# A change to a kernel

A Trainium2 kernel in Tile. Each change is traced through the code before it is run; then its result is given, and at the end why.

## The inputs

From the reference program:

~~~python
D_MODEL = 1024
BATCH = 1
SEQ = 512
DEPTH = 1
DA_HEADS = 4
DA_QK_DIM = 64
DA_V_DIM = 2 * DA_QK_DIM
SB_HEADS = 8
SB_DIM = 64
DIL_PAIRS = ((128, 1), (512, 4), (2048, 16))
DIL_GROUPS = len(DIL_PAIRS)
DIL_HEADS_PER_GROUP = 4
DIL_HEADS = DIL_GROUPS * DIL_HEADS_PER_GROUP
DIL_DIM = 128
N_BRANCHES = 3
Q_BLOCK = 128
D_FF = 4 * D_MODEL
PLE_DIM = 256
REL_BUCKETS = 32
REL_MAX_DIST = 2048
BIAS_HEADS = DA_HEADS + DIL_HEADS
DEEPNORM_ALPHA = (2 * DEPTH) ** 0.25
DEEPNORM_BETA = (8 * DEPTH) ** -0.25
LN_EPS = 1e-5
RMS_EPS = 1e-5
IN_SIZES = (
    DA_HEADS * 2 * DA_QK_DIM, DA_HEADS * 2 * DA_QK_DIM, DA_HEADS * DA_V_DIM,
    SB_HEADS * SB_DIM, SB_HEADS * SB_DIM, SB_HEADS * SB_DIM,
    DIL_HEADS * DIL_DIM, DIL_HEADS * DIL_DIM, DIL_HEADS * DIL_DIM,
    N_BRANCHES * D_MODEL,
)
VALUE_SLOTS = (2, 5, 8)
IN_COLS = sum(IN_SIZES)
DA_OUT = DA_HEADS * DA_V_DIM
SB_OUT = SB_HEADS * SB_DIM
DIL_OUT = DIL_HEADS_PER_GROUP * DIL_DIM
def setup_inputs(seed: int = 0) -> dict:
    key = jax.random.key(seed)
    ks = jax.random.split(key, 20)
    f32 = jnp.float32
    nrm = lambda k, shape, s: jax.random.normal(k, shape, f32) * s
    col_scale = jnp.concatenate([jnp.full((s,), DEEPNORM_BETA if idx in VALUE_SLOTS else 1.0, f32)
                                 for idx, s in enumerate(IN_SIZES)])
    return {
        "x": nrm(ks[0], (BATCH, SEQ, D_MODEL), 1.0),
        "p": nrm(ks[1], (DEPTH, BATCH, SEQ, PLE_DIM), 1.0),
        "w_in": nrm(ks[2], (DEPTH, D_MODEL, IN_COLS), D_MODEL ** -0.5) * col_scale,
        "da_lambda": nrm(ks[3], (DEPTH, 4, DA_QK_DIM), 0.1),
        "da_norm": 1.0 + nrm(ks[4], (DEPTH, DA_V_DIM), 0.02),
        "w_branch_da": nrm(ks[5], (DEPTH, DA_OUT, D_MODEL), DA_OUT ** -0.5),
        "w_branch_sb": nrm(ks[6], (DEPTH, SB_OUT, D_MODEL), SB_OUT ** -0.5),
        "w_branch_dil": nrm(ks[7], (DEPTH, DIL_OUT, D_MODEL), DIL_OUT ** -0.5),
        "w_out": nrm(ks[8], (DEPTH, D_MODEL, D_MODEL), D_MODEL ** -0.5 * DEEPNORM_BETA),
        "ln1_g": 1.0 + nrm(ks[9], (DEPTH, D_MODEL), 0.02),
        "ln1_b": nrm(ks[10], (DEPTH, D_MODEL), 0.02),
        "w_up": nrm(ks[11], (DEPTH, D_MODEL, D_FF), D_MODEL ** -0.5),
        "w_down": nrm(ks[12], (DEPTH, D_FF, D_MODEL), D_FF ** -0.5 * DEEPNORM_BETA),
        "w_ple_gate": nrm(ks[13], (DEPTH, D_MODEL, D_MODEL), D_MODEL ** -0.5),
        "w_ple": nrm(ks[14], (DEPTH, PLE_DIM, D_MODEL), PLE_DIM ** -0.5 * DEEPNORM_BETA),
        "ln2_g": 1.0 + nrm(ks[15], (DEPTH, D_MODEL), 0.02),
        "ln2_b": nrm(ks[16], (DEPTH, D_MODEL), 0.02),
        "rel_bias": nrm(ks[17], (REL_BUCKETS, BIAS_HEADS), 0.3),
    }
def setup_inputs(seed=0):
    import zlib
    import numpy as np
    out = dict(_drawn_inputs(seed))
    spreads = {}
    factors = {'da_lambda': 8.0,
     'da_norm': 22.946,
     'ln1_g': 2.783,
     'ln1_b': 2.817,
     'ln2_g': 8.232,
     'ln2_b': 8.189,
     'w_branch_dil': 3.966}
    for name, (base, spread) in spreads.items():
        noise = np.random.default_rng([zlib.crc32(name.encode()), seed]).standard_normal(out[name].shape)
        drawn = base * np.exp(spread * noise) if base else spread * noise
        out[name] = __import__('jax').numpy.asarray(drawn.astype(out[name].dtype))
    for name, factor in factors.items():
        out[name] = (out[name] * factor).astype(out[name].dtype)
    return out
~~~

## The kernel

This version passes the check below. Parts that the changes do not touch are left out, as marked.

~~~python
import math
from collections import deque
from contextlib import ExitStack
import numpy as np
import concourse.bass as bass
from concourse import mybir
from concourse.masks import make_identity
F32 = mybir.dt.float32
F32R = mybir.dt.float32r
BF16 = mybir.dt.bfloat16
AF = mybir.ActivationFunctionType
OP = mybir.AluOpType
# ... lines 13 to 24 left out
for _n, _s in (("da_q", 512), ("da_k", 512), ("da_v", 512), ("sb_q", 512), ("sb_k", 512),
               ("sb_v", 512), ("dl_q", 1536), ("dl_k", 1536), ("dl_v", 1536), ("gate", 3072)):
# ... lines 27 to 42 left out
def trunk(tc, a, out):
    nc = tc.nc
    es = ExitStack()
    with es:
        big = es.enter_context(tc.tile_pool(name="big", bufs=64))
        ring = es.enter_context(tc.tile_pool(name="ring", bufs=1))
        one = es.enter_context(tc.tile_pool(name="one", bufs=1))
# ... lines 50 to 56 stand in the diff
            return f"{s}_{uid[0]}"
        def slot(name, dt=F32):
            return big.tile([P, 512], dt, name=nm(name), tag="s", bufs=NSLOT)
        def small(name, n):
            return one.tile([P, n], F32, name=nm(name), tag=f"sm{n}", bufs=12 if n < 8 else 8)
        def mm_bank():
            return psum.tile([P, 512], F32, name=nm("mm"), tag="mm", bufs=2)
        def at_bank():
            return psum.tile([P, 512], F32, name=nm("at"), tag="at", bufs=6)
# ... lines 66 to 76 left out
        def split_psum(ps, name, scale=1.0):
            h = slot(name + "h", F32R)
            lo = slot(name + "l", F32R)
            nc.scalar.activation(h, ps, AF.Copy, scale=scale)
            nc.vector.scalar_tensor_tensor(lo, ps, scale, h.bitcast(F32), op0=OP.mult, op1=OP.subtract)
            return h, lo
        def sub_hi(o, ps, sc, hi):
            nc.vector.scalar_tensor_tensor(o, ps, sc, hi.bitcast(F32), op0=OP.mult, op1=OP.subtract)
        A, B = slice(0, 64), slice(64, 128)
        def evac_stacked(ps, name, sc):
            ta, tb = slot(name + "a", F32R), slot(name + "b", F32R)
            nc.scalar.activation(ta[A], ps[A], AF.Copy, scale=sc)
            nc.scalar.activation(tb[B], ps[B], AF.Copy, scale=sc)
# ... lines 90 to 92 left out
        def evac_twice(ps, name, sc):
            ta, tb = slot(name + "a", F32R), slot(name + "b", F32R)
            la, lb = slot(name + "la", F32R), slot(name + "lb", F32R)
            nc.scalar.activation(ta[A], ps[A], AF.Copy, scale=sc)
            nc.scalar.activation(tb[B], ps[B], AF.Copy, scale=sc)
# ... lines 98 to 100 left out
            nc.vector.tensor_copy(la[B], la[A].bitcast(F32))
            nc.scalar.copy(tb[A], tb[B].bitcast(F32))
            nc.vector.tensor_copy(lb[A], lb[B].bitcast(F32))
            return (ta, la), (tb, lb)
        def mm_pair(ps, st, tw, side, cs, cm, start, stop):
# ... lines 106 to 112 stand in the diff
        def load(src, w, own=False):
# ... lines 114 to 122 stand in the diff
                    copies.append((x[o], q[i]))
            for o, i in ((0, 1), (2, 3)):
                for q, x in zip(quads, t):
                    sums.append((x[o], q[i]))
            for o in (1, 3):
                for x in t:
                    sums.append((x[o], x[o // 2][:, :]))
            return [{1: q[0], 2: q[2], 3: q[3], 4: x[3], 5: x[0], 6: x[1], 7: x[2]} for q, x in zip(quads, t)]
# ... lines 131 to 152 stand in the diff
            return chunk_of(load(src, w))
        def fill():
            while st["dma"] < len(loads):
                s = loads[st["dma"]]
                while any(t is s["src"] for t, _ in sums):
                    add()
                if not s["own"]:
                    if len(placed) >= RAW and placed[-RAW]["uses"]:
                        break
                    placed.append(s)
                if s["own"]:
                    s["raw"] = slot("rawx")[:, :s["w"]]
                else:
                    r = ring.tile([P, 1024], F32, name=nm("raw"), tag="raw", bufs=RAW)
                    s["raw"] = r[:, :s["w"]]
                if 0 < st["dma"] < ORDERED:
                    with tc.issue_after(st["load"]):
                        i = nc.sync.dma_start(s["raw"], s["src"])
                else:
                    i = nc.sync.dma_start(s["raw"], s["src"])
                st["load"] = getattr(i, "ins", i)
                if st["dma"] == AHEAD:
                    tc.add_manual_dep(st["load"], st["warm"].name, mybir.DependencyInfo(
# ... lines 176 to 178 left out
        def issue_split():
            with ExitStack() as ties:
                for i in tie:
                    ties.enter_context(tc.issue_after(i))
                split_next()
# ... lines 184 to 189 stand in the diff
                parts = [(h[:, :w], lo[:, :w], 0, w)]
                c["h"], c["l"] = parts[0][:2]
            else:
                parts = c["dst"]
            for h, lo, a0, a1 in parts:
                raw = c["from"]["raw"][:, a0:a1]
                i = nc.vector.tensor_copy(h, raw) if c.get("dve") else nc.scalar.copy(h, raw)
                st["cast"] = getattr(i, "ins", i)
                casts.append(st["cast"])
                i = nc.vector.tensor_sub(lo, raw, h.bitcast(F32))
                st["low"] = getattr(i, "ins", i)
            c["from"]["uses"] -= 1
            st["split"] += 1
        def pump(limit, most=2):
            n = 0
            while n < most and st["split"] < len(chunks) and st["split"] < limit + RING:
# ... lines 206 to 210 left out
        def item(cs, mm, ev, need=None, bank=None, size=4):
            items.append({"c": cs, "mm": mm, "ev": ev, "need": need, "bank": bank, "size": size})
# ... lines 213 to 217 left out
        def x_chunk(k):
            c = chunk_of(load(xt[:, k, :], 512, True))
# ... lines 220 to 223 left out
        scale = {"da_q": 0.125, "sb_q": 0.125, "dl_q": 128.0 ** -0.5}
        def t_item(nt, name, j):
            w = a["wt"][nt - 2]
            cs = [chunk(w.rearrange("p k m -> p (k m)"), 1024)]
            def mm(ps):
                c = cs[0]
# ... lines 230 to 234 left out
            item(cs, mm, t_evac(name, j))
        def t_evac(name, j):
            def ev(ps):
                sc = scale.get(name, 1.0)
                if name in ("sb_k", "da_q"):
                    T[name, j] = evac_stacked(ps, name, sc)
                elif name in ("sb_q", "da_k"):
                    T[name, j] = evac_twice(ps, name, sc)
                else:
# ... lines 244 to 249 left out
                    if name == "dl_q":
                        nc.scalar.activation(o, i, AF.Copy, scale=sc)
# ... lines 252 to 254 left out
            return ev
        def first_item():
            w = a["w0"].rearrange("p k m -> p (k m)")
            cs = {}
            for k in range(8):
                x_chunk(k)
                if k in (0, 1, 2, 4, 6):
                    n = 256 if k < 2 else 512
                    c = chunk_of(load(w[:, 256 * k:256 * k + n], n, True))
                    c["dve"] = k == 0
                    for i in range(n // 256):
                        cs[k + i] = (c, 256 * i)
            def mm(ps):
                for k in range(8):
                    c, o = cs[k]
                    for i, (m, x) in enumerate((("h", xh), ("h", xl), ("l", xh))):
# ... lines 271 to 273 left out
            def ev(ps):
                for t in range(2):
                    t_evac(*order[t][1:])(ps[t])
            item([cs[k][0] for k in (0, 1, 2, 4, 6)], mm, ev, bank=lambda: (at_bank(), at_bank()))
        def v_items(nv, name, g):
            cs = [chunk(a["wv"][nv, c].rearrange("p k n -> p (k n)"), 1024) for c in range(4)]
            for tt in range(4):
                def mm(ps, tt=tt):
                    for k in range(8):
                        c = cs[k // 2]
# ... lines 284 to 293 left out
                def ev(ps, tt=tt):
                    if name == "sb_v":
                        v = [slot(name, F32R).rearrange("p (h two d) -> p h two d", two=2, d=64) for _ in range(2)]
# ... lines 297 to 306 left out
                item(cs if tt == 3 else [], mm, ev, need=cs)
# ... lines 308 to 317 left out
        oT = {}
        oTs = {}
        merged = {}
        at = {}
        def hook(n, f):
            at.setdefault(n, []).append(f)
        B0, B1 = slice(0, 256), slice(256, 512)
        XS = (6, 7, 3)
        cut = {}
        def quarters(bh, bl):
            ops = {}
            for p, k0, t in ((1, 0, B0), (2, 4, B0), (4, 4, B1), (5, 0, B1)):
                ops[p] = [[(b[:, k0:k0 + 4, t], 0, 4)] for b in (bh, bl)]
            for p in XS:
                ops[p] = [[(slot("xs", F32R).rearrange("p (k t) -> p k t", k=2), 2 * i, 2 * i + 2) for i in range(2)]
                          for _ in range(2)]
# ... lines 334 to 346 stand in the diff
                    if p in (1, 6, 7, 4):
                        return chain["X", r]
                    if two and p in (5, 3):
                        return chain["Y", r]
# ... lines 351 to 353 left out
                def mm(ps):
                    q = slice(r * P, r * P + P)
                    for k in range(4):
                        c = cs[k // 2]
# ... lines 358 to 364 left out
                def ev(ps):
# ... lines 366 to 371 left out
                    elif p == 2:
# ... lines 373 to 375 left out
                    elif p == 7:
# ... lines 377 to 379 left out
                    elif p == 3:
                        t = cut.pop((6, r))
                        if two:
                            nc.vector.tensor_sub(t, ps, t)
                        else:
                            nc.vector.tensor_add(t, ps, t)
# ... lines 386 to 395 stand in the diff
        gate_t = {}
        def gate_fin(i):
            def fin(tt, half, src):
                t = src
                if (tt, half) in ((2, 0), (3, 0)):
                    t = slot("gt")
                    nc.scalar.copy(t, src)
                gate_t[i, tt, half] = t
            return fin
        x_ops = {}
# ... lines 406 to 411 left out
        def x_sum(p, kp):
            a11, a21, a12, a22 = [xq[kp, i] for i in (1, 5, 2, 4)]
            src = {5: a22, 6: a22, 7: a11, 3: a12}[p]
            o, i, j = {5: (OP.subtract, a21, a22), 6: (OP.subtract, a22, a11), 7: (OP.subtract, a11, a21),
                       3: (OP.add, a12, a22)}[p]
            if p == 5:
                if not x_ops:
                    x_ops.update(quarters(xhT, xlT))
                h, lo = [b[:, 2 * kp:2 * kp + 2, B1] for b in (xhT, xlT)]
            else:
                h, lo = [part[kp][0] for part in x_ops[p]]
            nc.vector.tensor_tensor(src, i, j, op=o)
# ... lines 424 to 434 stand in the diff
                hook(gates_at + 2 * n + kp, lambda kp=kp, p=p: x_sum(p, kp))
        def branch(i, by_row):
# ... lines 437 to 449 stand in the diff
                nc.scalar.activation(t, t, AF.Sigmoid)
            for n, (tt, half) in enumerate(todo):
                key = i, tt, half
                hook(b0 + n - 1 if i or n else b0, lambda key=key: sig(key))
                for c in range(2):
                    if cs[half, c] is None:
                        cs[half, c] = chunk(a["wb"][i, half, c].rearrange("p k n -> p (k n)"), 1024)
                need = [cs[half, c] for c in range(2)]
                def mm(ps, tt=tt, need=need):
                    q = slice(tt * P, tt * P + P)
                    for k in range(4):
                        c = need[k // 2]
                        s = slice((k % 2) * 512, (k % 2) * 512 + 512)
                        h, lo = oTs[4 * i + k]
                        nc.tensor.matmul(ps, h[:, q], c["h"][:, s], start=k == 0, stop=False)
                        nc.tensor.matmul(ps, h[:, q], c["l"][:, s], start=False, stop=False)
                        nc.tensor.matmul(ps, lo[:, q], c["h"][:, s], start=False, stop=k == 3)
                def ev(ps, tt=tt, half=half, key=key):
                    g = gate_t.pop(key)
                    nc.vector.tensor_mul(g, g, ps)
                    if (tt, half) not in merged:
                        merged[tt, half] = g
                        return
                    nc.vector.tensor_add(merged[tt, half], merged[tt, half], g)
# ... lines 474 to 482 stand in the diff
        x1Tl = {}
        acc = {}
        lnc = {}
        def ln_consts(g, b):
            for n in (g, b):
                t = [slot(n) for _ in range(2)]
                for h in range(2):
                    src = a[n]
                    nc.sync.dma_start(t[h], bass.AP(tensor=src.tensor, offset=src.offset + 512 * h,
                                                      ap=[[0, P], [1, 512]]))
                lnc[n] = t
        def layer_norm(ts, g, b, fin):
# ... lines 495 to 500 left out
            nc.vector.tensor_scalar(r, mv[:, 1:2], EPS, None, op0=OP.add)
            nc.gpsimd.tensor_tensor(r, r, mhalf, OP.pow)
            for h in range(2):
                nc.vector.scalar_tensor_tensor(ts[h], ts[h], mv[:, 0:1], lnc[g][h], op0=OP.subtract, op1=OP.mult)
            for h in range(2):
                nc.vector.scalar_tensor_tensor(ts[h], ts[h], r, lnc[b][h], op0=OP.mult, op1=OP.add)
                fin(h, ts[h])
        def layer_norm_act(ts, sm, g, b, fin):
# ... lines 509 to 511 left out
            nc.vector.tensor_scalar(nmu, sm[:, 0:1], sm[:, 1:2], -1.0 / D, op0=OP.add, op1=OP.mult)
# ... lines 513 to 515 left out
            nc.vector.tensor_scalar(r, sq[:, 0:1], sq[:, 1:2], 1.0 / D, op0=OP.add, op1=OP.mult)
            nc.vector.tensor_scalar(r, r, EPS, None, op0=OP.add)
            nc.gpsimd.tensor_tensor(r, r, mhalf, OP.pow)
            for h in range(2):
                nc.vector.scalar_tensor_tensor(ts[h], ts[h], nmu, lnc[g][h], op0=OP.add, op1=OP.mult)
            def rest():
                for h in range(2):
                    nc.vector.scalar_tensor_tensor(ts[h], ts[h], r, lnc[b][h], op0=OP.mult, op1=OP.add)
# ... lines 524 to 532 left out
        def wout_items():
            for half in range(2):
                cs = [chunk(a["wo"][half, c].rearrange("p k n -> p (k n)"), 1024) for c in range(4)]
                for tt in range(4):
                    def mm(ps, tt=tt, cs=cs):
                        q = slice(tt * P, tt * P + P)
                        for k in range(8):
                            c = cs[k // 2]
# ... lines 541 to 547 left out
                    def ev(ps, tt=tt, half=half):
                        y = xn.pop((tt, half))
                        nc.vector.scalar_tensor_tensor(y, y, ALPHA, ps, op0=OP.mult, op1=OP.add)
                        x1[tt, half] = y
                        if half:
                            pending.append(ln1_gen(tt))
                    item(cs if tt == 3 else [], mm, ev, need=cs)
        def turn(tt):
# ... lines 556 to 559 left out
            for half in range(2):
                tp = at_bank()
                for b in range(4):
                    nc.tensor.transpose(tp[:, b * P:b * P + P], merged[tt, half][:, b * P:b * P + P], ident)
                t3 = tp.rearrange("p (k t) -> p k t", k=4)
# ... lines 565 to 569 left out
        def fold4(ops, tiles, tt):
# ... lines 571 to 574 left out
            def split_part(p, src):
                for (h, a0, a1), (lo, _, _) in zip(*ops[p]):
                    nc.scalar.copy(h[:, :, q], src[:, a0:a1, :])
                    nc.vector.tensor_sub(lo[:, :, q], src[:, a0:a1, :], h[:, :, q].bitcast(F32))
            tps = []
            for h in range(2):
                tp = at_bank()
                for b in range(4):
                    nc.tensor.transpose(tp[:, b * P:b * P + P], tiles[h][:, b * P:b * P + P], ident)
                tps.append(tp.rearrange("p (k t) -> p k t", k=4))
            def raw(i):
# ... lines 586 to 590 left out
            if tt < 2:
                split_part(1, tps[0])
                split_part(2, tps[1])
                raws[r] = [raw(0), raw(1)]
# ... lines 595 to 597 left out
            a22 = raw(1)
# ... lines 599 to 611 left out
        def ln1_gen(tt):
# ... lines 613 to 617 left out
            yield from fold4(x1_ops, [x1[tt, 0], x1[tt, 1]], tt)
        ple = {}
        def ple_items():
            cs = [chunk(a["wp"][half].rearrange("p k n -> p (k n)"), 1024) for half in range(2)]
            for half in range(2):
                for tt in range(4):
                    def mm(ps, tt=tt, half=half):
                        c = cs[half]
# ... lines 626 to 632 left out
                    def ev(ps, tt=tt, half=half):
# ... lines 634 to 636 left out
                    item([cs[half]] if tt == 3 else [], mm, ev, need=cs, size=1)
# ... lines 638 to 641 left out
        def wg_fin(tt, half, src):
            g = src if (tt, half) in ((0, 0), (1, 0)) else slot("sg2")
            nc.scalar.activation(g, src, AF.Sigmoid)
            gated.append((tt, half, g))
            while gated and gated[0][:2] in ple:
                use(*gated.popleft())
        def use(tt, half, g):
            nc.vector.tensor_mul(g, g, ple.pop((tt, half)))
            t = x1[tt, half]
            nc.vector.scalar_tensor_tensor(t, t, ALPHA, g, op0=OP.mult, op1=OP.add)
# ... lines 652 to 661 left out
        def mlp_items():
            nb = 7
            up_w, down_w = {}, {}
            def weights(b):
                q = [[a["wu"][b, i].rearrange("p j k m -> p (j k m)") for i in range(4)]]
                if b:
                    q.append([a["wd"][b - 1, i].rearrange("p k n -> p (k n)") for i in range(4)])
                w = totals(q)
                up_w[b] = w[0]
                if b:
                    down_w[b - 1] = w[1]
# ... lines 673 to 679 left out
            def squared(t, src):
                nc.scalar.activation(t, src, AF.Relu)
                nc.scalar.activation(t, t, AF.Square)
            def up_item(b, p):
                c = chunk(up_w[b][p], 1024)
                def bank():
# ... lines 686 to 688 left out
                def mm(ps):
# ... lines 690 to 699 left out
                def ev(ps):
# ... lines 701 to 710 left out
                    elif p == 7:
# ... lines 712 to 729 left out
            def jobs_of(b):
# ... lines 731 to 742 left out
                later.append(lambda: minus(5, a21, a22))
                later.append(lambda: minus(6, a11, l[5]))
                later.append(lambda: put(2, a12))
                later.append(lambda: put(5, l[5]))
                later.append(lambda: minus(7, a21, a11, a11))
                later.append(lambda: put(6, l[6]))
                later.append(lambda: minus(3, a12, l[6], a12))
                later.append(lambda: put(3, l[3]))
                later.append(lambda: put(7, l[7]))
                later.append(lambda: put(4, a22))
            def jobs(n):
                for _ in range(n):
                    if later:
                        later.popleft()()
            def down(b, p, r, c, free=(), njobs=0):
                last = b == nb - 1
                stays = p in (1, 6, 7)
                def bank():
# ... lines 761 to 763 left out
                def mm(ps):
# ... lines 765 to 775 left out
                def ev(ps):
# ... lines 777 to 785 left out
                    elif p == 6:
# ... lines 787 to 790 left out
                    elif p == 7:
# ... lines 792 to 794 left out
                item(list(free), mm, ev, need=[c], bank=bank if stays else None, size=1)
            def plain(cs, c2, c3, c4):
                sums, held = {}, []
                s6 = slot("bn6e")[:, :18].rearrange("p (a b) -> p a b", b=6)
                ends = [(0, slice(0, 512)), (1, slice(0, 256)), (1, slice(256, 512))]
                def part(tt, half, cc):
                    n = cc.stop - cc.start
                    r = tt % 2
                    p, cp = {(0, 0): (2, c2), (0, 1): (3, c3), (1, 0): (4, c4)}.get((tt // 2, half), (0, None))
                    def mm(ps):
# ... lines 805 to 813 left out
                        for i in range(4):
                            h, lo = left[nb, 11 + 10 * (tt // 2) + i % 2]
                            q = slice((i // 2) * 256 + r * P, (i // 2) * 256 + r * P + P)
                            c = cs[i % 2, half]
# ... lines 818 to 821 left out
                    def ev(ps):
                        t = acc[tt, half]
                        if tt < 3:
                            if not half:
                                sums[tt] = small("lsm", 2)
                            nc.vector.scalar_tensor_tensor(t, t, 1.0, ps, op0=OP.mult, op1=OP.add,
                                                           accum_out=sums[tt][:, half:half + 1])
                            if half:
# ... lines 830 to 832 left out
                                rest = layer_norm_act([acc[tt, 0], acc[tt, 1]], sums[tt], "ln2_g", "ln2_b", fin)
                                if tt == 2:
                                    held.append(rest)
# ... lines 836 to 846 left out
                    if (tt, half, cc) == (3, *ends[2]):
                        free = list(cs.values())
                    item(free, mm, ev, need=list(cs.values()) + ([cp] if p else []),
                         bank=at_bank if tt == 3 else None)
                def last_norm():
# ... lines 852 to 855 left out
                    nc.vector.tensor_scalar(r, mv[:, 1:2], EPS, None, op0=OP.add)
                    nc.gpsimd.tensor_tensor(r, r, mhalf, OP.pow)
                    for h in range(2):
                        nc.vector.scalar_tensor_tensor(ts[h], ts[h], mv[:, 0:1], lnc["ln2_g"][h], op0=OP.subtract,
                                                       op1=OP.mult)
                    for i, (h, cc) in enumerate(ends):
                        nc.vector.scalar_tensor_tensor(ts[h][:, cc], ts[h][:, cc], r, lnc["ln2_b"][h][:, cc],
                                                       op0=OP.mult, op1=OP.add)
# ... lines 864 to 874 left out
            def downs(b):
                w = down_w[b]
                c = {}
                def go(p, r):
                    if p not in c:
                        c[p] = chunk(w[p], 1024)
# ... lines 881 to 884 left out
                if b == nb - 1:
                    for p in (2, 3, 4):
                        c[p] = chunk(w[p], 1024)
                    return [c[p] for p in (2, 3, 4)]
            for b in range(nb + 1):
                weights(b)
# ... lines 891 to 899 left out
            plain({(i // 2, i % 2): chunk(wd[i].rearrange("p k n -> p (k n)"), 1024) for i in range(4)}, *c234)
            job_runner.append(jobs)
        wout_at = len(items)
        wout_items()
        gate_of_ple = seven(wg_w, x1_ops, wg_fin, True)
# ... lines 905 to 925 left out
        nc.gpsimd.affine_select(tri_f, ones_f, pattern=[[-1, P]], compare_op=OP.is_ge, fill=0.0,
                                base=0, channel_multiplier=1)
# ... lines 928 to 930 left out
        nc.gpsimd.affine_select(mask_f[:, 1, :], mask_f[:, 1, :], pattern=[[-1, P]], compare_op=OP.is_ge,
                                fill=0.0, base=0, channel_multiplier=1)
# ... lines 933 to 944 left out
        def rel_vec(cols, segs):
            for src, d0, n in segs:
                ps = at_bank()
                nc.tensor.matmul(ps[0:4, :n], rel[:, cols], src, start=True, stop=True)
# ... lines 949 to 952 left out
        def shifted(h0, n, m):
            ts = []
            per = 512 // m
            for i in range(0, n, per):
# ... lines 957 to 961 left out
                ts.append(t)
# ... lines 963 to 967 left out
                nc.vector.tensor_copy(f.rearrange("p (h m) -> p h m", m=m)[:, :, ::-1],
                                      t.rearrange("p (h m) -> p h m", m=m))
                outs += [f[:, m * e:m * e + m] for e in range(512 // m)]
            return outs
# ... lines 972 to 982 stand in the diff
            yield from rel_vec(slice(12, 16), [(oh[2][:33, 256:512], 0, 256)])
            tab_g0 = shifted(4, 4, 256)
            tab_g1 = shifted(8, 4, 128)
            tab_g2 = shifted(12, 4, 128)
# ... lines 987 to 995 left out
        lam = one.tile([P, 1], F32, name="lam")
        gcol = one.tile([P, 1], F32, name="gcol")
        fold = one.tile([P, P], F32, name="fold")
        foldT = one.tile([P, P], F32, name="foldT")
# ... lines 1000 to 1006 stand in the diff
            lams.append(lamt)
            nc.sync.dma_start(rel[0:32, :], a["rel"])
            nc.sync.dma_start(gcol, a["da_norm"])
            nc.sync.dma_start(fold, a["perm"][:, 0:P])
# ... lines 1011 to 1013 left out
        def make_lam():
            lamt = lams[0]
            lp = one.tile([P, 2], F32, name="lp")
            for i in range(2):
                nc.vector.scalar_tensor_tensor(lamt[:, 2 * i, :], lamt[:, 2 * i, :], 1.0, lamt[:, 2 * i + 1, :],
                                               op0=OP.mult, op1=OP.mult, accum_out=lp[:, i:i + 1])
            nc.scalar.activation(lp, lp, AF.Exp)
            nc.vector.tensor_sub(lam, lp[:, 0:1], lp[:, 1:2])
            nc.vector.tensor_scalar(lam, lam, LAM_INIT, -1.0, op0=OP.add, op1=OP.mult)
            nc.vector.tensor_scalar(gcol, gcol, 1.0 - LAM_INIT, None, op0=OP.mult)
        pTs = {}
        def load_pT():
            for k in range(2):
                raw, h, lo = slot("pT"), slot("pTh", F32R), slot("pTl", F32R)
                nc.sync.dma_start(raw, a["pT"][:, k, :])
                nc.scalar.copy(h, raw)
                nc.vector.tensor_sub(lo, raw, h.bitcast(F32))
                pTs[k] = (h, lo)
        def sb_head(hd):
            pr, side = hd // 2, hd % 2
# ... lines 1034 to 1037 left out
            bank = [at_bank() for _ in range(3)]
            for kb, bi, c0, n in reversed(blk):
                ps = bank[bi][:, c0:c0 + n]
# ... lines 1041 to 1050 left out
            for bi in (2, 1, 0):
                n = w[bi]
                ps = bank[bi][:, :n]
                e = slot("e")[:, :n]
                with ExitStack() as behind:
                    if hd == 0 and bi == 2:
                        behind.enter_context(tc.issue_after(st["cast"]))
                    nc.scalar.activation(e, ps, AF.Abs)
                nc.scalar.activation(e, e, AF.Exp, scale=-1.0)
                ln = nc.scalar.activation(e, e, AF.Ln, bias=1.0)
                nc.vector.scalar_tensor_tensor(e, ps, 0.0, e, op0=OP.max, op1=OP.add)
# ... lines 1062 to 1065 left out
                if hd == 0:
# ... lines 1067 to 1076 left out
                elif bi == 1:
# ... lines 1078 to 1085 left out
            for kb, bi, c0, n in reversed(blk):
                ps = bank[bi][:, c0:c0 + n]
                for hl in (sph, spl):
                    nc.tensor.matmul(ps, tri_r, hl[bi][:, c0:c0 + n], start=False, stop=False, skip_group_check=True)
                if kb < 3:
                    n2, hl = later[kb]
                    for t in hl:
                        nc.tensor.matmul(bank[bi][:, c0 + n - n2:c0 + n], ones_r, t, start=False, stop=False,
# ... lines 1094 to 1098 left out
                nc.scalar.activation(e, bank[bi][:, :n], AF.Exp)
# ... lines 1100 to 1109 left out
            for kb, bi, c0, n in blk:
                v = V["sb_v", 0, kb][hd // 4][:, hd % 4]
# ... lines 1112 to 1115 left out
            done = 4 + pr in oT
            if not done:
                oT[4 + pr] = slot("oT")
            t = slot("ot")
            nc.scalar.copy(t[A], po[B, :])
            nc.vector.tensor_add(oT[4 + pr][rs, :], po[A, :], t[A])
# ... lines 1122 to 1125 left out
        def da_block(hd, qb):
            while ("da_q", hd) not in T or ("da_k", hd) not in T:
# ... lines 1128 to 1131 left out
            for m in range(2):
                ps = at_bank()
                mm_pair(ps[:, :nk], T["da_q", hd], T["da_k", hd], m, slice(qb * P, qb * P + P), slice(0, nk),
                        True, True)
                t = slot("lg")[:, :n]
                nc.vector.tensor_tensor_reduce(out=t, in0=ps[:, :n], in1=tab_da[hd][:, 384 - 128 * qb:512],
                                               scale=1.0, scalar=-3.0e38, op0=OP.add, op1=OP.max,
                                               accum_out=mx[:, m:m + 1])
                lg.append(t)
            nc.vector.tensor_scalar(mx, mx, -1.0, None, op0=OP.mult)
# ... lines 1142 to 1146 left out
            nc.vector.tensor_scalar(lg[1], lg[1], r[:, 1:2], None, op0=OP.mult)
            nc.vector.scalar_tensor_tensor(lg[0], lg[0], r[:, 0:1], lg[1], op0=OP.mult, op1=OP.add)
            for _ in range(3):
                yield
            tp = at_bank()
            for b in range(qb + 1):
                nc.tensor.transpose(tp[:, b * P:b * P + P], lg[0][:, b * P:b * P + P], ident)
            wT = slot("wT")[:, :n]
            cp(wT, tp[:, :n])
# ... lines 1156 to 1159 left out
            if hd not in da_po:
                da_po[hd] = at_bank()
                da_left[hd] = 4
                da_ss[hd] = small("ms", 4)
            po = da_po[hd]
            qs = slice(qb * P, qb * P + P)
            for kb in range(qb + 1):
                nc.tensor.matmul(po[:, qs], wT[:, kb * P:kb * P + P], V["da_v", 0, kb][:, hd * P:hd * P + P],
                                 start=kb == 0, stop=kb == qb, skip_group_check=True)
            scr = one.tile([P, P], F32, name=nm("scr"), tag="scr", bufs=2)
            ss = da_ss[hd]
            nc.scalar.activation(scr, po[:, qs], AF.Square, accum_out=ss[:, qb:qb + 1])
            da_left[hd] -= 1
            if da_left[hd] == 0:
                yield
                nc.vector.tensor_scalar(ss, ss, 1.0 / P, EPS, op0=OP.mult, op1=OP.add)
                nc.gpsimd.tensor_tensor(ss, ss, mhalf.to_broadcast([P, 4]), OP.pow)
                on = slot("on")
                nc.vector.tensor_mul(on.rearrange("p (b d) -> p b d", b=4), po.rearrange("p (b d) -> p b d", b=4),
                                     ss.unsqueeze(2).to_broadcast([P, 4, P]))
                yield
                yield
# ... lines 1182 to 1191 stand in the diff
                yield
            q = [T["dl_q", 4 * g + hd] for g in range(3)]
            k = [T["dl_k", 4 * g + hd] for g in range(3)]
            stt = one.tile([P, 2, 8], F32, name=nm("st"), tag="st", bufs=4)
            L0 = [slot("L0"), slot("L0")]
# ... lines 1197 to 1199 left out
            for qb, (bi, c0, n) in enumerate(pos):
# ... lines 1201 to 1203 left out
            for qb, (bi, c0, n) in enumerate(pos):
                nc.vector.tensor_tensor_reduce(out=L0[bi][:, c0:c0 + n], in0=ps0[bi][:, c0:c0 + n],
                                               in1=tab_g0[hd][:, 256 - n:256], scale=1.0, scalar=-3.0e38,
                                               op0=OP.add, op1=OP.max, accum_out=stt[:, 0, 4 + qb:5 + qb])
            nm0 = small("nm", 8)
            nc.vector.tensor_scalar(nm0[:, 4:8], stt[:, 0, 4:8], -1.0, None, op0=OP.mult)
            for qb, (bi, c0, n) in enumerate(pos):
# ... lines 1211 to 1220 left out
            for c in range(4):
                s = slice(c * P, c * P + P)
                for g in range(2):
                    o = L12[c // 2][:, (c % 2) * 256 + g * P:(c % 2) * 256 + g * P + P]
                    tab = (tab_g1, tab_g2)[g][hd]
                    nc.vector.tensor_tensor_reduce(out=o, in0=ps12[g][:, s], in1=tab, scale=1.0,
                                                   scalar=-3.0e38 if g == 0 else ma[:, c:c + 1], op0=OP.add,
                                                   op1=OP.max,
                                                   accum_out=ma[:, c:c + 1] if g == 0 else stt[:, 0, c:c + 1])
            nc.vector.tensor_scalar(nm0[:, 0:4], stt[:, 0, 0:4], -1.0, None, op0=OP.mult)
# ... lines 1231 to 1248 left out
            nc.vector.tensor_reduce(oth[:, :, 0:4], sel[:, 0:32].rearrange("p (b a c) -> p a c b", b=4, a=2),
                                    axis=mybir.AxisListType.X, op=OP.add)
            nc.vector.tensor_reduce(oth[:, :, 4:8], sel[:, 32:64].rearrange("p (c a b) -> p a b c", c=4, a=2),
                                    axis=mybir.AxisListType.X, op=OP.add)
# ... lines 1253 to 1263 left out
            for qb, (bi, c0, n) in enumerate(pos):
                nc.vector.tensor_scalar(L0[bi][:, c0:c0 + n], L0[bi][:, c0:c0 + n], mxx[:, 4 + qb:5 + qb], None,
                                        op0=OP.mult)
            for c in range(4):
                o = L12[c // 2][:, (c % 2) * 256:(c % 2) * 256 + 256]
                nc.vector.tensor_scalar(o, o, mxx[:, c:c + 1], None, op0=OP.mult)
            yield
            src0 = {}
            for qb, (bi, c0, n) in enumerate(pos):
# ... lines 1273 to 1275 left out
            for half in range(2):
                tp = at_bank()
                lst = [(kb, qb) for kb in (2 * half, 2 * half + 1) for qb in (kb, kb + 1) if qb < 4]
                for i, (kb, qb) in enumerate(lst):
                    nc.tensor.transpose(tp[:, i * P:i * P + P], src0[qb, kb], ident)
                t = slot("pt0")
                cp(t[:, :len(lst) * P], tp[:, :len(lst) * P])
                t0.append(t)
            yield
            t12 = []
            for g in range(2):
                tp = at_bank()
                for c in range(4):
                    nc.tensor.transpose(tp[:, c * P:c * P + P],
                                        L12[c // 2][:, (c % 2) * 256 + g * P:(c % 2) * 256 + g * P + P], ident)
                t = slot("pt12")
                cp(t, tp)
                t12.append(t)
# ... lines 1294 to 1297 left out
            hs = slice(hd * P, hd * P + P)
# ... lines 1299 to 1307 left out
            t = slot("oT")
            nc.scalar.copy(t, po)
            oT[8 + hd] = t
# ... lines 1311 to 1313 left out
        waiting = deque()
        for hd in range(8):
            waiting.append((3, sb_head(hd), SB_PERIOD))
        for hd in range(4):
            waiting.append((3, dil_head(hd), DIL_PERIOD))
        for hd in range(4):
            for qb in range(4):
                waiting.append((2, da_block(hd, qb), DA_PERIOD))
# ... lines 1322 to 1326 left out
        def step():
            clock[0] += 1
            if waiting and sum(e[0] for e in active) + waiting[0][0] <= BANKS and clock[0] - last[0] >= gap[0] \
                    and not (len(waiting) == 20 and active):
                active.append(waiting.popleft() + (clock[0],))
# ... lines 1332 to 1350 left out
        for n, it in enumerate(items):
            if n == first_branch:
                while active or waiting:
                    step()
            for f in at.get(n, ()):
                f()
            need = it["need"] or it["c"]
            while any("h" not in c for c in need):
                pump(freed, 1)
            if prev is not None:
                prev[0]["ev"](prev[1])
            pump(freed, {1: 3, 3: 0, 4: 0}.get(n, 1 if n < 10 else 2))
            if n == 8:
                tie.clear()
            if n == 4:
                with tc.issue_after(st["load"]):
# ... lines 1367 to 1370 left out
            if n == 13:
                pending.append(tables())
            if n == 22:
                turn_tables()
            if n == DA_TABS:
                da_tables()
            if n == DA_TABS + 4:
# ... lines 1378 to 1387 stand in the diff
                ln_consts("ln1_g", "ln1_b")
                for tt in range(4):
                    load_xn(tt)
            if n == drain[0] - 12:
                ln_consts("ln2_g", "ln2_b")
            for f in job_runner:
                f(extra.get(n, 0))
            if n > 1:
                step()
            ps = it["bank"]() if it["bank"] else mm_bank()
            for _ in it["mm"](ps) or ():
# ... lines 1399 to 1402 left out
        prev[0]["ev"](prev[1])
# ... lines 1404 to 1409 left out
def _constants():
    oh = np.zeros((33, 1536), np.float32)
    def fill(c0, n, dist, valid):
        b = np.where(valid, _bucket(dist), 32)
        oh[b, c0 + np.arange(n)] = 1.0
# ... lines 1415 to 1428 left out
    return oh, np.concatenate([fold, fold.T], axis=1), exf
def _layout(x, p, w_in, da_lambda, da_norm, w_branch_da, w_branch_sb, w_branch_dil, w_out, ln1_g, ln1_b,
# ... lines 1431 to 1433 left out
    tiles, vs = [], []
    order = main_order()
    for kind, name, j in order:
        if kind == "T":
            c0 = OFF[name] + 128 * j
            tiles.append(w_in[:, c0:c0 + 128].reshape(8, 128, 128).transpose(1, 0, 2))
        else:
            c0 = OFF[name] + 512 * j
            vs.append(w_in[:, c0:c0 + 512].reshape(4, 2, 128, 512).transpose(0, 2, 1, 3))
# ... lines 1443 to 1447 left out
    oh, perm, exf = _constants()
    return {
# ... lines 1450 to 1455 left out
        "wga": c(np.stack([blocks(w_in[:, OFF["gate"] + 1024 * i:OFF["gate"] + 1024 * i + 1024]) for i in range(3)])),
# ... lines 1457 to 1466 left out
        "onehot": oh, "perm": perm, "exf": exf,
    }
def kernel(**inputs):
    import concourse.bacc as _bacc
    import concourse.tile as _tile
    from concourse import mybir as _mybir
    from concourse.bass_utils import run_bass_kernel_spmd as _run
# ... lines 1474 to 1485 left out
~~~

## The check

Each version is built for the chip and then run in the instruction-level simulator with its race detector on. The run must end, and the outputs must be finite and agree with the reference within bounds. A version can fail by a data race, a semaphore race, a deadlock, NaN or inf, wrong values, a read of memory that it has not written, or a refusal by the build. The simulator fills memory that was never written with NaN and refuses most reads of bytes that still belong to an earlier tile. Tile gives a tile its slot at its first write; tiles of one tag take their slots in the order in which the code first writes them, while other ready work may be reordered; a deadlock over slots is found when the kernel is built.

## Change 1, to the kernel above

~~~diff
--- before.py
+++ after.py
@@ -50,7 +50,7 @@
         psum = es.enter_context(tc.tile_pool(name="psum", bufs=1, space=bass.MemoryType.PSUM))
         dram = es.enter_context(tc.tile_pool(name="dram", bufs=1, space=bass.MemoryType.DRAM))
         nc.scalar.preload_act_table_set("natural_log_exp_and_others")
-        NSLOT = 48
+        NSLOT = 44
         uid = [0]
         def nm(s):
             uid[0] += 1
@@ -106,7 +106,7 @@
             hi, lo = tw[side]
             nc.tensor.matmul(ps, st[side][:, cs], hi[:, cm], start=start, stop=False, skip_group_check=True)
             nc.tensor.matmul(ps, st[side][:, cs], lo[:, cm], start=False, stop=stop, skip_group_check=True)
-        RING, RAW = 7, 4
+        RING, RAW = 7, 6
         ORDERED, AHEAD = 17, 4
         loads, copies, sums, chunks, placed = [], deque(), deque(), [], []
         st = {"dma": 0, "split": 0}
@@ -114,9 +114,18 @@
             s = {"src": src, "w": w, "uses": 0, "own": own}
             loads.append(s)
             return s
-        def totals(quads):
+        def totals(quads, mixed=False):
             def new():
                 return dram.tile([P, 1024], F32, name=nm("total"), tag=nm("total"), bufs=1)
+            if mixed:
+                t = [(new(), new()) for _ in quads]
+                for o in range(2):
+                    for q, x in zip(quads, t):
+                        copies.append((x[o], q[3 * o]))
+                for o in range(2):
+                    for q, x in zip(quads, t):
+                        sums.append((x[o], q[1]))
+                return [{1: q[0], 2: q[2], 3: q[3], 5: x[0], 7: x[1]} for q, x in zip(quads, t)]
             t = [[new() for _ in range(4)] for _ in quads]
             for o, i in ((0, 0), (2, 1), (1, 3), (3, 2)):
                 for q, x in zip(quads, t):
@@ -131,22 +140,24 @@
         casts = deque(maxlen=3)
         LEAD = 24
         moved = [0, 0]
-        def add():
-            if copies and moved[0] < moved[1] + LEAD:
+        def add(only=False):
+            if copies and (only or moved[0] < moved[1] + LEAD):
                 moved[0] += 1
                 t, s = copies.popleft()
                 wide = [x.rearrange("(a b) m -> a (b m)", b=4) for x in (t[:, :], s)]
                 with tc.issue_after(st["load"]):
                     nc.sync.dma_start(*wide)
-            elif sums:
+            elif sums and not only:
                 moved[1] += 1
                 t, s = sums.popleft()
                 i = nc.gpsimd.dma_start(t, s, accum_op=OP.add, max_dma_last_dim=2048)
                 tc.add_manual_dep(getattr(i, "ins", i), casts[0].name, mybir.DependencyInfo(
                     mybir.DependencyClass.Sync, mybir.DependencyReason.DATA), reason="one sum at a time")
-        def chunk_of(s):
-            c = {"from": s, "w": s["w"]}
+        def chunk_of(s, plus=None):
+            c = {"from": s, "w": s["w"], "plus": plus}
             s["uses"] += 1
+            if plus:
+                plus["uses"] += 1
             chunks.append(c)
             return c
         def chunk(src, w):
@@ -184,6 +195,10 @@
         def split_next():
             c = chunks[st["split"]]
             w = c["w"]
+            if c["plus"]:
+                raw = c["from"]["raw"]
+                nc.vector.tensor_add(raw, raw, c["plus"]["raw"])
+                c["plus"]["uses"] -= 1
             if c.get("dst") is None:
                 h = ring.tile([P, 1024], F32R, name=nm("wh"), tag="wh", bufs=RING)
                 lo = ring.tile([P, 1024], F32R, name=nm("wl"), tag="wl", bufs=RING)
@@ -334,13 +349,13 @@
             return ops
         def operand(ops, p, k, t):
             return [next(b[:, k - k0, t] for b, k0, k1 in part if k0 <= k < k1) for part in ops[p]]
-        def block_weights(name, i=None):
+        def block_weights(name, i=None, mixed=False):
             src = a[name] if i is None else a[name][i]
-            w = totals([[src[s, c].rearrange("p k n -> p (k n)") for s in range(4)] for c in range(2)])
-            return {p: [x[p] for x in w] for p in range(1, 8)}
+            w = totals([[src[s, c].rearrange("p k n -> p (k n)") for s in range(4)] for c in range(2)], mixed)
+            return {p: [x[p] for x in w] for p in w[0]}
         def seven(ws, ops, fin, two):
             chain = {}
-            def one_item(p, r, cs):
+            def one_item(p, r, cs, frees=None):
                 def bank():
                     if p == 1 or two and p == 5:
                         chain["XY"[p == 5], r] = at_bank()
@@ -386,10 +401,27 @@
                         fin(r, 1, t)
                     else:
                         fin(r + 2, 0, ps)
-                item(cs if r else [], mm, ev, need=cs, bank=bank, size=2)
+                if frees is None:
+                    frees = cs
+                item(frees if r else [], mm, ev, need=cs, bank=bank, size=2)
+            raw = {}
+            def weights(p):
+                if 6 in ws:
+                    return [chunk(w, 1024) for w in ws[p]]
+                base, more = {6: (5, 3), 4: (5, 2)}.get(p, (p, None))
+                for q in (base, more):
+                    if q and q not in raw:
+                        raw[q] = [load(w, 1024) for w in ws[q]]
+                return [chunk_of(raw[base][c], more and raw[more][c]) for c in range(2)]
             def emit(*ps_):
+                if 6 not in ws:
+                    made = {p: weights(p) for p in (1, 5, 6, 4, 7, 3, 2)}
+                    for p in (1, 5, 6, 7, 4, 3, 2):
+                        for r in range(2):
+                            one_item(p, r, made[p], {4: made[4] + made[7], 7: []}.get(p))
+                    return
                 for p in ps_:
-                    cs = [chunk(w, 1024) for w in ws[p]]
+                    cs = weights(p)
                     for r in range(2):
                         one_item(p, r, cs)
             return emit
@@ -424,11 +456,11 @@
             nc.scalar.copy(h, src)
             nc.vector.tensor_sub(lo, src, h.bitcast(F32))
         GATES = (1, 2, 0)
-        gate_w = [block_weights("wga", i) for i in GATES]
+        gate_w = [block_weights("wga", i, n > 0) for n, i in enumerate(GATES)]
         wg_w = block_weights("wg")
         gates_at = len(items)
-        for n, i in enumerate(GATES):
-            seven(gate_w[n], x_ops, gate_fin(i), False)(1, 2, 5, 6, 7, 3, 4)
+        def gate(n):
+            seven(gate_w[n], x_ops, gate_fin(GATES[n]), False)(1, 2, 5, 6, 7, 3, 4)
         for kp in range(2):
             hook(gates_at - 2 + kp, lambda kp=kp: x_load(kp))
             for n, p in enumerate((5, 6, 7, 3)):
@@ -437,13 +469,13 @@
             b0 = len(items)
             cs = {(half, c): None for half in range(2) for c in range(2)}
             todo = [(tt, half) for tt in range(4) for half in range(2)] if by_row else \
-                [(tt, half) for half in range(2) for tt in range(4)]
+                [(tt, half) for half in (1, 0) for tt in range(4)]
             def halves(k):
                 h, lo = slot("oTh", F32R), slot("oTl", F32R)
                 cp(h, oT[4 * i + k])
                 nc.vector.tensor_sub(lo, oT[4 * i + k], h.bitcast(F32))
                 oTs[4 * i + k] = (h, lo)
-            for k in range(4 if i else 0):
+            for k in range(4):
                 hook(b0 - 4 + k, lambda k=k: halves(k))
             def sig(key):
                 t = gate_t[key]
@@ -474,9 +506,12 @@
                     if by_row and half:
                         pending.append(turn(tt))
                 item(need if tt == 3 else [], mm, ev, need=need, size=2)
+        gate(0)
+        gate(1)
+        branch(2, False)
+        gate(2)
         first_branch = len(items)
         branch(0, False)
-        branch(2, False)
         branch(1, True)
         x1 = {}
         x1T = {}
@@ -972,11 +1007,6 @@
         tab_da = tab_g0 = tab_g1 = tab_g2 = None
         def tables():
             nonlocal tab_g0, tab_g1, tab_g2
-            oh = [slot("oh") for _ in range(3)]
-            ohd = a["onehot"]
-            nc.sync.dma_start(oh[0][:33, :], ohd[:, 0:512])
-            nc.sync.dma_start(oh[1][:33, :], ohd[:, 512:1024])
-            nc.sync.dma_start(oh[2][:33, :], ohd[:, 1024:1536])
             yield from rel_vec(slice(0, 4), [(oh[0][:33, :], 0, 512), (oh[1][:33, 0:128], 512, 128)])
             yield from rel_vec(slice(4, 8), [(oh[1][:33, 128:512], 0, 384)])
             yield from rel_vec(slice(8, 12), [(oh[2][:33, 0:256], 0, 256)])
@@ -1000,7 +1030,11 @@
         exf = one.tile([P, 8], F32, name="exf")
         pick = one.tile([P, 64], F32, name="pick")
         lams = []
+        oh = []
         def load_consts():
+            for i in range(3):
+                oh.append(slot("oh"))
+                nc.sync.dma_start(oh[i][:33, :], a["onehot"][:, 512 * i:512 * i + 512])
             lamt = slot("lamt")[:, :256].rearrange("p (a b) -> p a b", a=4)
             src = a["da_lambda"]
             nc.sync.dma_start(lamt, bass.AP(tensor=src.tensor, offset=src.offset, ap=[[0, P], [64, 4], [1, 64]]))
@@ -1182,10 +1216,8 @@
                 tp = at_bank()
                 for b in range(4):
                     nc.tensor.transpose(tp[:, b * P:b * P + P], on[:, b * P:b * P + P], ident)
-                h, lo = slot("oTh", F32R), slot("oTl", F32R)
-                nc.scalar.activation(h, tp, AF.Copy, scale=gcol)
-                nc.vector.scalar_tensor_tensor(lo, tp, gcol, h.bitcast(F32), op0=OP.mult, op1=OP.subtract)
-                oTs[hd] = (h, lo)
+                oT[hd] = slot("oT")
+                nc.scalar.activation(oT[hd], tp, AF.Copy, scale=gcol)
             yield
         def dil_head(hd):
             while any(("dl_q", 4 * g + hd) not in T or ("dl_k", 4 * g + hd) not in T for g in range(3)):
@@ -1378,10 +1410,10 @@
                 turn_da()
             if n >= 7 and not wout_at + 5 <= n < wout_at + 20:
                 due[0] += it["size"]
-                rate = 1.8 if n < gates_at else 4.5 if n < first_branch else 2.4 if n < wout_at else 5.5
+                rate = 2.4 if n < gates_at else 4.5 if n < first_branch else 2.4 if n < wout_at else 5.5
                 while due[0] >= rate:
                     due[0] -= rate
-                    add()
+                    add(n < 23)
             if n == wout_at + 2:
                 load_pT()
             if n == wout_at - 6:
~~~

### Trace

1. Hunks in order.
- `NSLOT` 48→44: tag "s", [P,512] F32.
- `RAW` 4→6: tag "raw", [P,1024] F32.
- `totals(mixed)`: two DRAM tiles per quad instead of four.
- `add(only)`: copies without the `LEAD` limit, no sums.
- `chunk_of(plus)` and `split_next`: in-place VectorE add on a raw tile.
- `block_weights`, `seven`: mixed path with new product order and `frees`.
- Gates 1 and 2 mixed; `gate(n)` function; branch 2 moved before gate 2.
- `branch`: half 1 first; `halves` now also for i=0.
- `oh` loads moved into `load_consts`.
- `da_block` ends in a fp32 `oT[hd]` instead of the `oTs` pair.
- Rate 1.8→2.4; `add(n < 23)`.

2. Space. Four slots of 512·4 = 2048 bytes give back 8192 bytes per partition; two raw tiles of 1024·4 add 8192. The net is 0 bytes, so the SBUF total does not move.

3. Do the mixed sums equal the old ones? Old: x0=q0+q1, x2=q1+q3, then `sums.append((x[o], x[o // 2][:, :]))` gives x1=q3+x0 and x3=q2+x1, used as 5, 7, 6, 4. New: copies q[0] and q[3], both plus q[1], give 5=q0+q1 and 7=q3+q1. For 6, `(5, 3)` adds raw 3 (q3) to raw 5. For 4, `(5, 2)` adds q2 to the same raw, which already holds q0+q1+q3 because chunk 6 is split first in `(1, 5, 6, 4, 7, 3, 2)`. The result is the full sum. Raws 3 and 2 are only read by the add, so chunks 3 and 2 still see q3 and q2. Values agree.

4. Is the in-place add ordered? Chunk 5's cast and subtraction read raw 5 before `nc.vector.tensor_add(raw, raw, c["plus"]["raw"])` writes it. Both go through one tile, so the write-after-read against the ScalarE cast gets a semaphore from the framework. The Trainium skill says that VectorE's per-op drain alone does not make a same-engine read-after-write safe; here the dependency is on tracked tiles. Operands are SBUF fp32 starting at partition 0, so no quadrant mismatch arises.

5. Can the raw ring block? Loads per mixed gate are 1a 1b 5a 5b 3a 3b 2a 2b 7a 7b. Chunks are 1a 1b 5a 5b 6a 6b 4a 4b 7a 7b 3a 3b 2a 2b. Uses: 5 has three, 3 and 2 have two.
- 2a needs `placed[-6]`=1a at zero: done after chunk 0, while chunk 4a is index 6.
- 7a needs 5a at zero: after chunk 4a (index 6), before chunk 7a (index 8). 7b needs 5b: after index 7, before index 9.
- The next block's first load needs 3a: after chunk 10, while its first chunk is index 14.
Each load can be placed before its reader. The body of `pump` is left out, but the counts admit the order.

6. Can the wh/wl ring block? Items run 1,5,6,7,4,3,2, with `{4: made[4] + made[7], 7: []}`. The freed counts become 2,4,6,6,10,12,14, matching chunk order. Item 7 needs indices 8 and 9; with freed at 6 the limit is 6+7=13, so 9 is allowed. Item 3 needs 10 and 11: freed is at least 6, limit 13. Item 2 needs 12 and 13: freed 12, limit 19. No stall.

7. Is a DRAM total read before its sum? `while any(t is s["src"] for t, _ in sums): add()` still stands. Per block, copies equal sums (8 and 8, or 4 and 4) in the same target order, so the j-th sum needs the j-th copy. A sum is popped only when copies lead by 24 or are exhausted. `only` lets the lead grow past 24, after which `add()` pops sums. `add(True)` with no copies does nothing and is not inside a `while any` loop. Progress holds, and `casts` is not read while `only` is set.

8. Product order. Chain X serves `p in (1, 6, 7, 4)`, and the new order keeps 1, 6, 7, 4 in sequence. Product 3 pops `cut (6, r)`, written earlier. Product 2 is now last. Its evacuation, lines 373 to 375, is left out; the p=1 value must be kept outside the bank for it. Two PSUM tensor inputs to one VectorE instruction would be illegal, so a held SBUF value is consistent with this code. The lifetime of that value grows.

9. Gate tiles and `sig`. In branch 2, key (0,1) is taken at hook b0-1, gate item 13. Hooks precede that trip's evacuation, so items through 11 are evacuated. Product 3, r=0 is item 10, hence `gate_t[2,0,1]` exists. At b0 key (1,1) is item 11. Key (0,0), n=4, is at b0+3, and product 2 is items 12 and 13. The half-1-first order is what makes this work. Branch 0 takes two keys at b0, both from product 3. Branch 1's gate is the oldest. First use in `merged` is now branch 2 and `turn` stays with branch 1.

10. Are `oT` entries present? Branch 2 reads `oT[8..11]` four items ahead of its start, before the drain `while active or waiting`. Branch 0's new hooks read `oT[0..3]` at first_branch-4 to first_branch-1, also before the drain. A missing key would stop the build. Two gates are 28 items, then a branch is 8, a gate 14. The old drain stood after 42 gate items; branch 0's hooks now begin after 28+8+14-4=46. So the DA heads get four more trips than the old drain point. Whether heads end that soon depends on the periods and on lines 1332 to 1350, which are left out. No printed line shows a missing key.

11. Slots. At branch 2 the known holders are gates 16, `xs` 12, `oTs` 8, SB `oT` 4, and DA `oT` up to 4: 44 in all, equal to the new limit if no DA inputs remain live. This is tight. After branch 2 its 8 `oTs` go, and gate 2 adds 8 while `xs` for 6, 7 and 3 falls away. At the end there are 24 gate/merged tiles, 8 `oT` and the growing `oTs` pairs, which replace `oT`: at most 24+4+8=36 once DA `oT` is split. The old end held 24+8+8=40. Whether live DA tiles exceed the rest, and what the MLP phase needs, sits in left-out lines; a full total cannot be formed.

12. `oh` move. Rows 0:33 of three slots are written in `load_consts`, which also loads `rel`, needed by the same `rel_vec`. The tables start at n==13 and read only `[:33]`. `oh` is in the enclosing scope, so the name resolves. No unwritten read.

13. DA output. `nc.scalar.activation(oT[hd], tp, AF.Copy, scale=gcol)` is PSUM to SBUF fp32 with a [P,1] scale, legal. Keys 0..3 do not collide with `4 + pr in oT` or `8 + hd`. `halves` for i=0 then writes `oTs[0..3]` before branch 0's matmuls.

14. Weighing. Arithmetic, rings, sums and hook order close. Remaining risks are a slot deadlock from `NSLOT = 44` and a head unfinished at a pre-drain hook; both rest on unseen lines and neither is shown to occur. The riskiest new access is the shared raw 5 rewritten in place, closed by the split order with tile tracking and the `uses` count. The forecast is a pass.

Verdict before the run: it passes the check (chance of passing: 66 in 100).

### Result

The version deadlocked.

~~~text
DeadlockException: Deadlock detected!
Tile oTl_1229_4966 (needed by I-4968, InstTensorTensor from kernel.py::476) is waiting for a slot of tag 's' of pool 'big' (bufs=44); all of that tag's slots are held by cut_1045_4176, cut_1056_4217, cut_1077_4313, cut_1093_4369, cut_1101_4406, cut_1115_4453, cut_1166_4679, cut_1173_4705, cut_1177_4727, cut_1184_4753, cut_1186_4773, cut_1194_4805, gt_1148_4605, gt_1164_4663, gt_1197_4854, gt_1208_4889, oT_1074_4291, oT_1150_4612, oT_1196_4827, oT_306_761, oT_416_1244, oT_510_1691, oT_601_2128, oT_869_3484, oT_979_3952, oTh_1206_4885, oTh_1216_4916, oTh_1225_4946, oTh_1228_4965, oTl_1207_4886,  [cut]
Tile mm_1238_5028 (needed by I-5029, InstMatmult from kernel.py::496) is waiting for a slot of tag 'mm' of pool 'psum' (bufs=2); all of that tag's slots are held by mm_1236_4997, mm_1237_5012.
Tile raw_1252_5136 (needed by I-5137, InstDMACopy from kernel.py::183) is waiting for a slot of tag 'raw' of pool 'ring' (bufs=6); all of that tag's slots are held by raw_1205_4883, raw_1211_4895, raw_1214_4901, raw_1221_4938, raw_1224_4944, raw_1233_4988.
Tile wh_1248_5127 (needed by I-5129, InstTensorCopy from kernel.py::211) is waiting for a slot of tag 'wh' of pool 'ring' (bufs=7); all of that tag's slots are held by wh_1203_4879, wh_1209_4891, wh_1212_4897, wh_1219_4934, wh_1234_4990, wh_1240_5056, wh_1242_5061.
If the tiles on a line above must be live at the same time, raise bufs= for their tag or give some of them another tag.
  line 1514, in kernel: with _tile.TileContext(nc) as tc:
~~~

## Trying a fix

All 44 slots of tag 's' are taken when `halves` first writes `oTl_1229_4966`; the list is cut after `oTl_1207_4886`. It prints twelve `cut` and four `gt` (16 tiles of two gates), nine `oT`, four `oTh` and one `oTl`. Recounted, the nine are likely four SB, four DA and `oT[11]`; the cut part is likely two `oTl` and twelve `xs`. Branch 2's eighth half tile is then tile 45. Step 11 counted eight half tiles but not `oT[11]`, which the stalled subtraction still reads. The gates and `xs` are needed later, so nothing frees. `NSLOT = 44`, with branch 2 moved before gate 2, set it off; the full mm, raw and wh rings follow. A source must leave its slot before its pair is written. Staging it in a PSUM bank inside `halves` serves every branch and takes no SBUF.

~~~diff
--- before.py
+++ after.py
@@ -472,7 +472,9 @@
                 [(tt, half) for half in (1, 0) for tt in range(4)]
             def halves(k):
+                ps = at_bank()
+                nc.vector.tensor_copy(ps, oT[4 * i + k])
                 h, lo = slot("oTh", F32R), slot("oTl", F32R)
-                cp(h, oT[4 * i + k])
-                nc.vector.tensor_sub(lo, oT[4 * i + k], h.bitcast(F32))
+                cp(h, ps)
+                nc.vector.tensor_sub(lo, ps, h.bitcast(F32))
                 oTs[4 * i + k] = (h, lo)
             for k in range(4):
~~~

The copy's last read frees `oT[11]` before its pair is written: 43 slots become 42, then 44, which fits. The fp32 copy keeps the values, and the subtraction has one PSUM input. At these hooks the DA heads have likely ended and at most a chain bank or two is held, so the six `at` banks suffice. The larger risk is a later phase, in left-out lines, that needs more than 44 slots; the first deadlock would have hidden it. Chance of passing: 54 in 100.

The patched version passed the check.

The build now orders every tile with `NSLOT = 44`, and the check passes. This bears out the count; the names cut off stayed a guess, as did the DA and bank state. Not run on a chip, the patch cures the fault, at the price of one VectorE copy and a short-lived PSUM bank per `halves`. "A source must leave its slot": another slot would also serve, if SBUF had 2048 bytes more.

## Why change 1 failed

A tag has only its `bufs` slots, and an instruction that writes a new tile still holds the tiles it reads. The message and the build give that rule. Before the change two things protected these lines: 48 slots, and `branch(2, False)` after all three gates and branch 0, so that the last `xs` had been read before its `halves` ran.

On a chip. The build stops while the instructions are being ordered, so no program exists and nothing reaches a chip.

The trace in hindsight. Step 11 went wrong. It listed "gates 16, `xs` 12, `oTs` 8, SB `oT` 4, and DA `oT` up to 4: 44 in all, equal to the new limit if no DA inputs remain live", and then let the point go because "a full total cannot be formed". The source of the eighth tile was missing from that sum.

Step 14 then called the slot deadlock a risk resting on unseen lines, although step 11's own sum, with that source added and all four DA `oT` written, was already over the limit. The other risk it named, a head unfinished at a pre-drain hook, is not what the message reports, and the patched version builds and passes. The fear in the try's forecast, a later phase that needs more than 44 slots, did not come true either.

To carry over. When a change cuts a tag's `bufs` or moves a consumer ahead of work that still needs long-lived tiles, count the slots at the instruction that allocates the last tile, including that instruction's own inputs, and ask which holder can be released before it runs.
